# A change to a kernel

A Trainium2 kernel in Tile. Each change is traced through the code before it is run; then its result is given, and at the end why.

## The inputs

From the reference program:

~~~python
D_MODEL = 1024
BATCH = 1
SEQ = 1024
DEPTH = 1
DEC_BATCH = 8
DEC_SEQ = 8
PAST_LEN = 2048
PAGE_SIZE = 128
SSM_WIDTH = D_MODEL // 2
SSM_GROUP = 16
SSM_GROUPS = SSM_WIDTH // SSM_GROUP
SSM_STATE = 64
DT_MIN = 0.001
DT_MAX = 0.1
N_HEADS = 8
Q_LORA = 384
KV_LORA = 256
QK_NOPE = 64
QK_ROPE = 32
QK_HEAD = QK_NOPE + QK_ROPE
V_HEAD = 64
ROPE_THETA = 10000.0
ATTN_SCALE = QK_HEAD ** -0.5
Q_BLOCK = 128
D_FF = ((8 * D_MODEL // 3 + 255) // 256) * 256
PLE_DIM = 256
EPS = 1e-6
SPLIT_POINTS = (SSM_WIDTH,
                SSM_WIDTH + Q_LORA,
                SSM_WIDTH + Q_LORA + KV_LORA,
                SSM_WIDTH + Q_LORA + KV_LORA + QK_ROPE,
                SSM_WIDTH + Q_LORA + KV_LORA + QK_ROPE + D_MODEL)
D_IN = SPLIT_POINTS[-1] + D_MODEL
kernel_name = 'hybrid_s5_mla_decoder_step'
_first_inputs = setup_inputs
_narrow_inputs = setup_inputs
~~~

The reference program's inputs, by name, type and shape:

~~~text
x_prompt: float32 [1, 1024, 1024]
x_sample: float32 [8, 8, 1024]
p_prompt: float32 [1, 1, 1024, 256]
p_sample: float32 [1, 8, 8, 256]
cache_ckv: float32 [1, 160, 128, 256]
cache_kpe: float32 [1, 160, 128, 32]
state_ssm_re: float32 [1, 8, 32, 64]
state_ssm_im: float32 [1, 8, 32, 64]
page_table: int32 [8, 16]
norm_attn_g: float32 [1, 1024]
w_in: float32 [1, 1024, 3232]
q_norm_g: float32 [1, 384]
w_uq: float32 [1, 384, 8, 96]
kv_norm_g: float32 [1, 256]
w_uk: float32 [1, 256, 8, 64]
w_uv: float32 [1, 256, 8, 64]
q_norm_nope_g: float32 [1, 64]
q_norm_rope_g: float32 [1, 16]
k_norm_nope_g: float32 [1, 64]
k_norm_rope_g: float32 [1, 16]
ssm_lam_re: float32 [1, 32, 64]
ssm_lam_im: float32 [1, 32, 64]
ssm_log_dt: float32 [1, 32]
ssm_b_re: float32 [1, 32, 64, 16]
ssm_b_im: float32 [1, 32, 64, 16]
ssm_c_re: float32 [1, 32, 16, 64]
ssm_c_im: float32 [1, 32, 16, 64]
ssm_d: float32 [1, 512]
w_glu: float32 [1, 512, 512]
w_branch_a: float32 [1, 512, 1024]
w_branch_b: float32 [1, 512, 1024]
w_out: float32 [1, 1024, 1024]
norm_ffn_g: float32 [1, 1024]
w_gate: float32 [1, 1024, 2816]
w_up: float32 [1, 1024, 2816]
w_down: float32 [1, 2816, 1024]
norm_ple_g: float32 [1, 1024]
w_ple_gate: float32 [1, 1024, 1024]
w_ple: float32 [1, 256, 1024]
~~~

## The kernel

This version passes the check below. Parts that the changes do not touch are left out, as marked.

~~~python
import math
from collections import deque
from contextlib import ExitStack
import numpy as np
import concourse.bass as bass
import concourse.tile as tile
from concourse import mybir
from concourse._compat import with_exitstack
F32 = mybir.dt.float32
F32R = mybir.dt.float32r
I32 = mybir.dt.int32
AF = mybir.ActivationFunctionType
ALU = mybir.AluOpType
AX = mybir.AxisListType
PSUM = bass.MemoryType.PSUM
DRAM = bass.MemoryType.DRAM
SEQ = 1024
NB = 8
NQ = 8
NS = NB * NQ
NT = SEQ + NS
CH = ((0, 368), (368, 728), (728, 1088))
TOK = [128 * i for i in range(8)] + [NT - 128]
NTT = 9
NCHK = NT // 8
NPC = SEQ // 8
NH = 8
NPAGE = 16
NBLK = NPAGE + 1
REC = 672
FT = 22
FBLK = (4, 4, 4, 4, 3, 3)
EPS = 1e-6
SCALE = 96 ** -0.5
NEG = -1e30
MAGIC = 12582912.0
TWO_PI = 6.283185005187988
N_SLOTS = 38
WRB = 2
SW0 = 11
WT = (5, 1, 6, 4, 9, 3, 1, 17, 11)
PVLAG = 3
WQ0 = 7
WS = 1
KY = (1, 2, 1, 2)
VQ = 1
SY = (2, 1, 2, 5, 3, 2)
SQE = 1
DPW = (6, 8, 4)
ZPRE = 10
CY = (1.5,)
CW = (1, 1, 2, 4, 3, 2, 1, 2, 2, 2, 3)
QKLAG = 2
WC = (4.5, 0.5, 0, 1)
ULAG = 2
AY = (5, 1, 1)
PPS = 2
QKORD = (7, 6, 5, 4, 2, 3, 1, 0)
PTN = 4
NYP = (1, 2, 2)
ORD = 'stp'
PPG = 4
LY = (1,)
LV = 2
PSL = 2
PLD = 9
NLAG = 3
NRING = 4
NLD = 2
HT2 = NT // 2
HT4 = NT // 4
U_FF = 53
U_DN = U_FF + 2 * (FT - 1)
PROD = ((1, "a", 1), (2, "b", 1), (6, "a", 0), (7, "a", 0), (5, "c", 1), (3, "c", 0), (4, "a", 0))
class Arena:
    def __init__(self, pool, n):
        self.q = deque()
        self.total = 0
        self.tags = {}
        self.live = {}
        self.n = 0
        self.grow(pool, n)
    def get(self, shape, dt=F32, name="t"):
        if not self.q:
            raise RuntimeError("arena full: " + " ".join(sorted(self.live.values())))
        tag = self.q.popleft()
        self.n += 1
        nm = f"{name}_{self.n}"
        t = tag[0].tile(list(shape), dt, name=nm, tag=tag[1])
        self.tags[id(t)] = (tag, t)
        self.live[id(t)] = name
        return t
    def free(self, *ts):
        for t in ts:
            if isinstance(t, (list, tuple)):
                self.free(*t)
                continue
            tag, _ = self.tags.pop(id(t))
            del self.live[id(t)]
            self.q.append(tag)
    def grow(self, pool, n):
        for i in range(n):
            self.q.append((pool, f"s{self.total + i}"))
        self.total += n
def f(ap):
    return ap.bitcast(F32)
@with_exitstack
def body(ctx, tc, I, O):
    nc = tc.nc
    V, A, G, PE, SP = nc.vector, nc.scalar, nc.gpsimd, nc.tensor, nc.sync
    ctx.enter_context(tc.manual_schedule())
    cp = ctx.enter_context(tc.tile_pool(name="const", bufs=1))
    wp = ctx.enter_context(tc.tile_pool(name="wp", bufs=2))
    dr = ctx.enter_context(tc.tile_pool(name="dram", bufs=1, space=DRAM))
    cnt = [0]
    def T(pool, shape, dt=F32, name="c", tag=None, **k):
        cnt[0] += 1
        nm = f"{name}{cnt[0]}"
        return pool.tile(list(shape), dt, name=nm, tag=tag or nm, **k)
    cst = T(cp, list(I["cst"].shape), name="cst")
    col = 0
    def cslice(n):
        nonlocal col
        s = cst[:, col:col + n]
        col += n
        return s
# ... lines 127 to 147 left out
    NU = wsrc.shape[0]
    raws, his, los = {}, {}, {}
    nxt = {"load": 0, "split": 0, "blk": 0, "end": U_FF}
    def w_load():
        u = nxt["load"]
        if u < nxt["end"] and u < nxt["split"] + WRB:
            raws[u] = T(wp, [128, 8, 128], F32, "wr", tag="wr", bufs=WRB)
            SP.dma_start(raws[u], wsrc[u])
            nxt["load"] = u + 1
# ... lines 157 to 169 left out
    def w_block():
        b = nxt["blk"]
        nxt["blk"] = b + 1
        u, i = divmod(b, 8)
        if i == 0:
            while nxt["split"] <= min(u + 1, nxt["end"] - 1):
                w_split()
        return his[u][:, i, :], los[u][:, i, :]
    def w_unit():
        nxt["blk"] = -(-nxt["blk"] // 8) * 8
        w = w_block()
        u = nxt["blk"] // 8
        nxt["blk"] += 7
        return his[u].rearrange("p b c -> p (b c)"), los[u].rearrange("p b c -> p (b c)")
    side = []
    def spawn(gen, wait=0):
        side.append([gen, wait])
    def tick(n=1):
        for s in list(side):
            s[1] -= n
            if s[1] <= 0:
                try:
                    s[1] = next(s[0]) or 1
                except StopIteration:
                    side.remove(s)
    def drain():
        while side:
            tick(1000)
    sb = ctx.enter_context(tc.tile_pool(name="sb", bufs=1))
    S = Arena(sb, N_SLOTS)
    def split(hi, lo, x, g=None, leng=None):
        if g is None:
            A.activation(hi, x, AF.Copy)
            (leng or V).tensor_tensor(lo, x, f(hi), op=ALU.subtract)
        else:
            A.activation(hi, x, AF.Copy, scale=g)
            V.scalar_tensor_tensor(lo, x, g, f(hi), op0=ALU.mult, op1=ALU.subtract)
    def mm3(ps, xh, xl, first, last, w=None, chunks=CH, tk=True):
        wh, wl = w or w_block()
        for j, (a, b) in enumerate(((wh, xh), (wh, xl), (wl, xh))):
            for c, (c0, c1) in enumerate(chunks):
                PE.matmul(ps[c][:, :c1 - c0], a, b[:, c0:c1], start=first and j == 0, stop=last and j == 2)
        if tk:
            tick()
    def rsqrt(out, x, n, t1, t2):
        V.tensor_scalar(t1, x, 1.0 / n, EPS, op0=ALU.mult, op1=ALU.add)
        V.tensor_scalar(out.bitcast(I32), t1.bitcast(I32), -0.5, 1597463007.0, op0=ALU.mult, op1=ALU.add)
        for _ in range(3):
            V.tensor_tensor(t2, out, out, op=ALU.mult)
            V.scalar_tensor_tensor(t2, t2, -0.5, t1, op0=ALU.mult, op1=ALU.mult)
            V.scalar_tensor_tensor(out, t2, 1.5, out, op0=ALU.add, op1=ALU.mult)
    def small(shape, dt=F32):
        return T(cp, shape, dt, "sm", tag="sm%d" % int(np.prod(shape[1:])), bufs=2 if np.prod(shape[1:]) > 200 else 4)
    def token_sums(x, y=1):
        yield y
        p = m1()
        for t in range(NTT):
            PE.matmul(p[:, t * 2:t * 2 + 2], x[:, TOK[t]:TOK[t] + 128], ones[:, 0:2], start=True, stop=True)
        S.free(x)
        return p[:, :NTT * 2].rearrange("p (t n) -> p t n", n=2)
    def run(gen):
        try:
            while True:
                next(gen)
        except StopIteration as e:
            return e.value
    def row_bcast(psget, cols, out):
        for t0, t1 in ((0, 4), (4, 8), (8, 9)):
            p = psget()
            for t in range(t0, t1):
                PE.transpose(p[:, (t - t0) * 128:(t - t0 + 1) * 128], cols[:, t:t + 1].to_broadcast([128, 128]), ident)
            if t0 < 8:
                A.activation(out[:, t0 * 128:t1 * 128], p, AF.Copy)
            else:
                A.activation(out[:, 1024:1088], p[:, 64:128], AF.Copy)
    def stats(acc, n, out, rb, y=(1, 1, 2)):
        if len(acc) > 1:
            V.tensor_tensor(acc[0], acc[0], acc[1], op=ALU.add)
            S.free(acc[1])
        yield y[0]
        p = yield from token_sums(acc[0], y[1])
        rsqrt(out, p[:, :, 0], n, small([128, NTT]), small([128, NTT]))
        yield y[2]
        row_bcast(m1, out, rb)
    def sum_squares(k, x, acc):
        if k < 2:
            A.activation(acc[k], x, AF.Square)
        else:
            s = S.get([128, NT], name="sq")
            A.activation(s, x, AF.Square)
            V.tensor_tensor(acc[k % 2], acc[k % 2], s, op=ALU.add)
            S.free(s)
# ... lines 262 to 268 left out
    pM = ctx.enter_context(tc.tile_pool(name="psM", bufs=1, space=PSUM))
    psA = tc.tile_pool(name="psA", bufs=1, space=PSUM)
    pA = psA.__enter__()
    mi = [0]
    def d3():
        return [T(pA, [128, 512], F32, "d", tag="d", bufs=6) for _ in range(3)]
    def m1(tag=None):
        mi[0] += 1
        return T(pM, [128, 512], F32, "m", tag=tag or ("mA", "mB")[mi[0] % 2])
    onesr = T(cp, [128, 8], F32R, name="onesr")
    ind8r = T(cp, [128, 32], F32R, name="ind8r")
# ... lines 280 to 299 left out
    def u_raw(m):
        t = S.get([128, NT], name="ur")
        for c, (c0, c1) in enumerate(CH):
            A.activation(t[:, c0:c1], ps2[m][c][:, :c1 - c0], AF.Copy)
        uraw.append(t)
# ... lines 305 to 332 left out
    def mtile(evac):
        ps = d3()
        for k in range(8):
            mm3(ps, xh[k], xl[k], k == 0, k == 7)
        evac(ps)
    def ev_gate(m, dst):
        def ev(ps):
            t = S.get([128, NT], name="gt")
            for c, (c0, c1) in enumerate(CH):
                V.tensor_tensor(t[:, c0:c1], ps[c][:, :c1 - c0], Rb[:, c0:c1], op=ALU.mult)
            A.activation(t, t, AF.Sigmoid)
            G.dma_start(dst[m], t)
            S.free(t)
        return ev
    def u_store(m, src):
        t = S.get([128, 8, NCHK], name="u")
        for c, (c0, c1) in enumerate(CH):
            V.tensor_tensor(t[:, :, c0 // 8:c1 // 8].rearrange("p s j -> p j s"),
                            src[c].rearrange("p (j s) -> p j s", s=8),
                            Rb[:, c0:c1].rearrange("p (j s) -> p j s", s=8), op=ALU.mult)
        G.dma_start(uS[m].rearrange("p (s j) -> p s j", s=8), t)
        S.free(t)
    def ev_u(m):
        def ev(ps):
            if m == 2:
                for i in range(2):
                    u_store(i, [uraw[i][:, c0:c1] for c0, c1 in CH])
                    S.free(uraw[i])
            u_store(m, [ps[c][:, :c1 - c0] for c, (c0, c1) in enumerate(CH)])
        return ev
    Cab = S.get([128, 2, 32, 16], name="Cab")
    SP.dma_start(Cab, I["Cab"])
    SM = {}
    def ssm_tables():
# ... lines 367 to 369 left out
        def tiny(dt=F32):
            tn[0] += 1
            if dt is F32:
                return tp[(tn[0] - 1) // 32][:, (tn[0] - 1) % 32, :]
            return T(cp, [128, 32], dt, "tr")
        def tt(a, b, op, out=None):
            o = tiny() if out is None else out
            V.tensor_tensor(o, a, b, op=op)
            return o
        def frac(p):
            k = tiny()
            V.tensor_scalar(k, p, MAGIC, MAGIC, op0=ALU.add, op1=ALU.subtract)
            return tt(p, k, ALU.subtract)
        def fine_exp(out, x, sh):
            b = [S.get(sh, name="fe") for _ in range(4)]
            ki = S.get(sh, I32, name="fi")
            y, k, r, p = b
            V.tensor_scalar(y, x, -87.0, 88.0, op0=ALU.max, op1=ALU.min)
            V.tensor_scalar(k, y, 1.4426950408889634, MAGIC, op0=ALU.mult, op1=ALU.add)
            V.tensor_scalar(k, k, MAGIC, None, op0=ALU.subtract)
# ... lines 390 to 412 left out
        def ts(a, c):
            o = tiny()
            V.tensor_scalar(o, a, c, None, op0=ALU.mult)
            return o
# ... lines 417 to 422 left out
        V.tensor_scalar(t1h, tot, 3072.0, 3072.0, op0=ALU.add, op1=ALU.subtract)
# ... lines 424 to 431 left out
        def wrap():
            V.tensor_scalar(kk, ph, MAGIC, MAGIC, op0=ALU.add, op1=ALU.subtract)
            V.tensor_tensor(ph, ph, kk, op=ALU.subtract)
# ... lines 435 to 440 left out
        V.tensor_tensor(ph, ph, kk2, op=ALU.add)
# ... lines 442 to 444 left out
        V.tensor_scalar(ph2, ph, 0.25, None, op0=ALU.add)
        V.tensor_scalar(kk2, ph2, MAGIC, MAGIC, op0=ALU.add, op1=ALU.subtract)
        V.tensor_tensor(ph2, ph2, kk2, op=ALU.subtract)
# ... lines 448 to 462 left out
        V.tensor_scalar(Prs, Pr, sgn, None, op0=ALU.mult)
        V.tensor_scalar(Pin, Pi, -1.0, None, op0=ALU.mult)
        V.tensor_scalar(PiS, Pi, nsgn, None, op0=ALU.mult)
# ... lines 466 to 475 left out
        V.tensor_scalar(f2, fi, nsgn, None, op0=ALU.mult)
# ... lines 477 to 479 left out
        BB = S.get([128, 2, 32, 16], name="BB")
# ... lines 481 to 490 left out
    def ssm_block(q):
# ... lines 492 to 498 left out
        X = [S.get([128, 4, 9, 16], name="X") for _ in range(2)]
# ... lines 500 to 508 left out
        Y = S.get([128, 8, 8, 16], name="Y")
# ... lines 510 to 513 left out
        V.tensor_tensor(Y, Y, Y2, op=ALU.add)
# ... lines 515 to 518 left out
        for hf in range(2):
            kp = S.get([16, 4, 240], name="kp")
            G.memset(kp[:, :, 0:112], 0.0)
            p = m1()
            for i in range(4):
                g = 4 * hf + i
# ... lines 525 to 530 left out
            if WS & 1:
                yield 1
            p = m1()
            for i in range(4):
                PE.transpose(p[:, i * 128:(i + 1) * 128], Y[:, 4 * hf + i].rearrange("p s c -> p (s c)"), ident)
# ... lines 536 to 546 left out
        V.tensor_tensor(Tc, Ac, Bc, op=ALU.mult)
        V.tensor_tensor(t1, As, Bs, op=ALU.mult)
        V.tensor_tensor(Tc, Tc, t1, op=ALU.subtract)
        yield 1
        V.tensor_tensor(Ts, As, Bc, op=ALU.mult)
        V.tensor_tensor(t2, Ac, Bs, op=ALU.mult)
        V.tensor_tensor(Ts, Ts, t2, op=ALU.add)
# ... lines 554 to 558 left out
        for g in range(0, 8, 3):
            n = min(3, 8 - g)
            p = m1()
            for i in range(n):
                PE.matmul(p[:, i * NCHK:(i + 1) * NCHK], Mi[:, g + i, :], ug[:, g + i, :], start=True, stop=True)
# ... lines 564 to 567 left out
        yield WT[3]
        f3 = lambda x: x.rearrange("p g a b -> p g (a b)")
        vp = v[:, :, 0:NPC]
        def rot(src):
            V.tensor_tensor(f3(t1), src, f3(Tc), op=ALU.mult)
            V.tensor_tensor(f3(t2)[0:64], src[64:128], f3(Ts)[64:128], op=ALU.mult)
            V.tensor_tensor(f3(t2)[64:128], src[0:64], f3(Ts)[0:64], op=ALU.mult)
        rot(vp)
        V.tensor_tensor(t1, t1, t2, op=ALU.add)
# ... lines 577 to 592 left out
        V.tensor_tensor(e1, e1, e2, op=ALU.add)
# ... lines 594 to 597 left out
        for g in range(0, 8, 3):
            n = min(3, 8 - g)
            p = m1()
            for i in range(n):
                o = p[:, i * NCHK:(i + 1) * NCHK]
# ... lines 603 to 628 left out
    def ssm_all():
        yield from ssm_tables()
        for q in range(4):
            yield from ssm_block(q)
        S.free(SM["st"], SM["ct"], SM["pw"], SM["pw2"], SM["BB"], spA, Cab)
        SP.dma_start(O["ssm"], fin)
# ... lines 635 to 642 left out
    def ev_kv(ps):
        t = S.get([128, NT], name="kvr")
        for c, (c0, c1) in enumerate(CH):
            V.tensor_tensor(t[:, c0:c1], ps[c][:, :c1 - c0], Rb[:, c0:c1], op=ALU.mult)
        kvr.append(t)
    def ev_kr(ps):
        for j in range(2):
            t = S.get([48, NT], name="kpr")
            for c, (c0, c1) in enumerate(CH):
                V.tensor_tensor(t[:, c0:c1], ps[c][64 * j:64 * j + 48, :c1 - c0], Rb[64 * j:64 * j + 48, c0:c1],
                                op=ALU.mult)
            kpr.append(t)
# ... lines 655 to 673 left out
    def q_stats():
        pq = yield from token_sums(qacc[0], 3)
        r2 = small([128, NTT])
        V.tensor_tensor(r2, Rt, Rt, op=ALU.mult)
        V.tensor_tensor(r2, r2, pq[:, :, 0], op=ALU.mult)
        rsqrt(F1, r2, 384, small([128, NTT]), small([128, NTT]))
        V.tensor_tensor(F1, F1, Rt, op=ALU.mult)
        V.tensor_tensor(F2, F1, F1, op=ALU.mult)
# ... lines 682 to 686 left out
    def kv_latent():
# ... lines 688 to 694 left out
        for k in range(2):
# ... lines 696 to 704 left out
            yield 2
            pc = m1()
            PE.transpose(pc[:, 0:128], c[:, NT - 128:NT], ident)
            kc = slice(128 * k, 128 * k + 128)
# ... lines 709 to 713 left out
    KR = {}
# ... lines 715 to 721 left out
        V.tensor_tensor(r, x, cs[0], op=ALU.mult)
        G.tensor_tensor(sw, sw, cs[1], op=ALU.mult)
        yield 2
        V.tensor_tensor(r, r, sw, op=ALU.add)
# ... lines 726 to 759 left out
    def head_sums(sqs, out, y):
# ... lines 761 to 768 left out
        yield y
        p = m1()
        for t in range(NTT):
            PE.transpose(p[:, t * 8:(t + 1) * 8], row[:, TOK[t]:TOK[t] + 128], ident[0:8, 0:8])
# ... lines 773 to 777 left out
    def sq_split(x, ind):
        k = x.shape[0]
        hl = [S.get([k, NT], F32R, "sq") for _ in range(2)]
        split(hl[0], hl[1], x)
        S.free(x)
        sqs.extend((y, ind) for y in hl)
# ... lines 784 to 799 left out
    def k_rows():
        for t0 in (0, 4):
            p = m1()
            for t in range(4):
                PE.transpose(p[0:8, t * 128:(t + 1) * 128], rk[:, t0 + t, :], ident)
            cs = slice(t0 * 128, t0 * 128 + 512)
            split(rkr[0][:, cs], rkr[1][:, cs], p[0:8])
    def rk_rows(t0, hx):
        p = m1()
        for j in range(2):
            PE.matmul(p, hx, rkr[j][:, t0 * 128:t0 * 128 + 512], start=j == 0, stop=j == 1)
        return p
    def k_scale(m):
        for t0 in (0, 4):
            cs = slice(t0 * 128, t0 * 128 + 512)
            V.tensor_tensor(Kraw[m][:, cs], Kraw[m][:, cs], rk_rows(t0, hxr[:, 128 * m:128 * m + 128]), op=ALU.mult)
    def k_rope(r):
        x = S.get([128, SEQ], name="kr")
        for t0 in (0, 4):
            cs = slice(t0 * 128, t0 * 128 + 512)
            V.tensor_tensor(x[:, cs], kgt[:, cs], rk_rows(t0, hxr[:, 256 * r:256 * r + 256:2]), op=ALU.mult)
        yield 1
        h = S.get([128, SEQ], F32R, "krh")
        l = S.get([128, SEQ], F32R, "krl")
        split(h, l, x)
        for i, y in enumerate((h, l)):
            SP.dma_start(krS[i, r], f(y))
        S.free(x, h, l)
    Qraw = []
    HT = {}
# ... lines 830 to 837 left out
        V.scalar_tensor_tensor(Ql, q, g_qnope, f(Qh), op0=ALU.mult, op1=ALU.subtract)
# ... lines 839 to 843 left out
        (G if m else V).tensor_tensor(Kl, kk, f(Kh), op=ALU.subtract)
# ... lines 845 to 863 left out
    def k_side():
        yield from head_sums(sqs, ssk, KY[0])
        rsqrt(rk, ssk, 96, small([128, NTT, 8]), small([128, NTT, 8]))
        yield KY[1]
        k_rows()
# ... lines 869 to 878 left out
    def first_pair():
        while not Qraw or not {"qrope", "k0"} <= flags:
            yield 1
        yield from pair_prep(0)
        flags.add("prep")
# ... lines 884 to 925 left out
    V.tensor_tensor(ssq, ssq, F2[:, :, None].to_broadcast(b98), op=ALU.mult)
    rsqrt(rq, ssq, 96, small([128, NTT, 8]), small([128, NTT, 8]))
    V.scalar_tensor_tensor(rq, rq, SCALE, F1[:, :, None].to_broadcast(b98), op0=ALU.mult, op1=ALU.mult)
    nrq = T(cp, [128, NTT, 8], name="nrq")
    V.tensor_scalar(nrq, rq, -1.0, None, op0=ALU.mult)
    psA.__exit__(None, None, None)
    psC = tc.tile_pool(name="psC", bufs=1, space=PSUM, reuse_waits="tile")
# ... lines 933 to 935 left out
    def p_set(j):
        P = [S.get([128, 1024], name="P") for _ in range(4)]
        Pa.append(P)
        Pt.append([P[0][:, 0:128], P[1][:, 0:256], P[2][:, 0:384], Px[:, 512 * j:512 * j + 512], P[2][:, 384:1024],
                   P[1][:, 256:1024], P[0][:, 128:1024], P[3][:, 0:1024]])
    p_set(0)
    idr = T(cp, [128, 128], F32R, name="idr", tag="idr")
    A.activation(idr, ident, AF.Copy)
    cmr = T(cp, [128, 128], F32R, name="cmr", tag="cmr")
    A.activation(cmr, cmask, AF.Copy)
    Vt = []
    wuvh, wuvl = (w.rearrange("p (k c) -> p k c", k=2) for w in w_unit())
    def values(t):
        p = T(pC, [128, 512], F32, "PT", tag="PT", bufs=2)
        for k in range(2):
            for j, (a, b) in enumerate(((ch, wuvh), (ch, wuvl), (cl, wuvh))):
                PE.matmul(p, a[k][:, t * 128:(t + 1) * 128], b[:, k, :], start=k == 0 and j == 0, stop=k == 1 and j == 2)
        v = S.get([128, 8, 128], F32R, "V")
        Vt.append(v)
        yield
        pv = p.rearrange("p (h d) -> p h d", h=8)
        A.activation(v[:, :, 0:64], pv, AF.Copy)
        V.tensor_tensor(v[:, :, 64:128], pv, f(v)[:, :, 0:64], op=ALU.subtract)
    ptn = [0]
    def qk(h, i):
        Qh, Ql, Kh, Kl = HT[h]
        n = (i + 1) * 128
        s = T(pC, [128, 1024], F32, "S", tag="S", bufs=2)
        q0 = i * 128
        for c0 in range(0, n, 512):
            c1 = min(n, c0 + 512)
            for j, (a, b) in enumerate(((Qh, Kh), (Qh, Kl), (Ql, Kh))):
                PE.matmul(s[:, c0:c1], a[0:96, q0:q0 + 128], b[0:96, c0:c1], start=j == 0, stop=j == 2 and c1 < n)
        PE.matmul(s[:, q0:q0 + 128], idr, cmr, start=False, stop=True)
        sm = T(cp, [128, 4], F32, "sm4", tag="sm4", bufs=8)
        V.tensor_reduce(sm[:, 0:1], s[:, :n], axis=AX.X, op=ALU.max)
        V.tensor_tensor(sm[:, 1:2], sm[:, 0:1], nrq[:, i, h:h + 1], op=ALU.mult)
        for _ in range(QKLAG):
            yield
        P = Pt[h % 2][i]
        A.activation(P, s[:, :n], AF.Exp, bias=sm[:, 1:2], scale=rq[:, i, h:h + 1], accum_out=sm[:, 2:3])
        V.reciprocal(sm[:, 3:4], sm[:, 2:3])
        G.tensor_scalar(P, P, sm[:, 3:4], 1.0, op0=ALU.mult, op1=ALU.mult)
    outs = {}
    def pv(h, g, kt):
        last = 4 * g + 3
        if kt == 0:
            outs[g] = m1("mA" if g == 1 else "mB")
        o = outs[g]
        c0 = max(kt - 4 * g, 0) * 128
        if h == NH - 1 and kt % 2:
            p = T(pC, [128, 1024], F32, "S", tag="S", bufs=2)[:, 0:512]
        else:
            p = T(pC, [128, 512], F32, "PT", tag="PT", bufs=2)
        for i in range(max(kt, 4 * g), last + 1):
            j = (i - 4 * g) * 128
            PE.transpose(p[:, j:j + 128], Pt[h % 2][i][:, kt * 128:(kt + 1) * 128], ident)
        hl = ptb[ptn[0] % PTN]
        ptn[0] += 1
        split(hl[:, 0, c0:], hl[:, 1, c0:], p[:, c0:])
        for _ in range(PVLAG):
            yield
        for j in range(2):
            PE.matmul(o[:, c0:], Vt[kt][:, h, :], hl[:, j, c0:], start=kt == 0 and j == 0, stop=kt == last and j == 1)
        if kt == last:
            yield
            t = S.get([64, 2, 512], name="bo")
            A.activation(t[:, 0], o[64:128], AF.Copy)
            V.tensor_tensor(t[:, 1], o[0:64], t[:, 0], op=ALU.add)
            SP.dma_start(boS[h // 2][64 * (h % 2):64 * (h % 2) + 64, g * 512:(g + 1) * 512], t[:, 1])
            S.free(t)
    def window(h):
        qs_ = [(3 * n + WC[0], qk(h + 1, n)) for n in QKORD] if h + 1 < NH else []
        ps_ = []
        for g in (1, 0):
            for kt in range(4 * g + 4):
                ps_.append((1.7 * (4 - max(kt - 4 * g, 0)) + WC[1], g, kt))
        ps_ = [(c, pv(h, g, kt)) for c, g, kt in ps_] if h >= 0 else [(24, values(t)) for t in range(8)]
        qt, pt_ = sum(c for c, _ in qs_) or 1, sum(c for c, _ in ps_) or 1
        qd = pd = 0.0
        while qs_ or ps_:
            if h < 0:
                if "prep" not in flags and not ps_:
                    tick()
                    continue
                isq = qs_ and "prep" in flags and (not ps_ or len(qs_) * VQ >= len(ps_))
            else:
                isq = qs_ and (not ps_ or (qd + qs_[0][0] * WC[2]) / qt <= (pd + ps_[0][0] * WC[3]) / pt_)
            if isq:
                c, g = qs_.pop(0)
                qd += c
            else:
                c, g = ps_.pop(0)[0:2]
                pd += c
            next(g)
            step()
            active.append(g)
            tick()
    active = deque()
    def step():
        for _ in range(len(active)):
            x = active.popleft()
            if next(x, active) is not active:
                active.append(x)
    npool = I["recT"].shape[0] // 128
    recN, recT = (I[k].rearrange("(n p) r -> n p r", p=128) for k in ("recN", "recT"))
    pti = T(cp, [1, 128], I32, name="pti")
    SP.dma_start(pti, I["pt"])
    NP = NB * NPAGE
    rawT, rawN = {}, {}
    ldn = [0]
    def page_load(n):
        while ldn[0] < min(n, NP):
            p = ldn[0]
            ldn[0] += 1
            reg = SP.value_load(pti[0:1, p:p + 1], min_val=0, max_val=npool - 1)
            if p % 2 == 0:
                rawT[p // 2] = S.get([128, 2, 416], name="rawT")
            if p % 4 == 0:
                rawN[p // 4] = S.get([128, 4, 256], name="rawN")
            SP.dma_start(rawT[p // 2][:, p % 2], recT[bass.ds(reg, 1)].rearrange("o p r -> (o p) r"))
            SP.dma_start(rawN[p // 4][:, p % 4], recN[bass.ds(reg, 1)].rearrange("o p r -> (o p) r"))
    def d_prep():
        wuk = S.get([128, 2, 512], name="wuk")
        SP.dma_start(wuk, I["wuk"])
        wT = [S.get([64, 4, 256], name="wukT") for _ in range(2)]
        for i in range(2):
            SP.dma_start(wT[i], I["wukT"][:, 4 * i:4 * i + 4])
        page_load(4)
        knew = T(cp, [128, 128], F32R, name="knew")
        A.activation(knew, kst, AF.Copy)
        V.tensor_tensor(knew[64:128], kst[64:128], f(knew)[64:128], op=ALU.subtract)
        p = T(pC, [128, 1024], F32, "S", tag="S", bufs=2)[:, 0:512]
        for h in range(NH):
            PE.transpose(p[:, h * 64:(h + 1) * 64], rq[64:128, 8, h:h + 1].to_broadcast([64, 128]), ident[64:128, 64:128])
        V.scalar_tensor_tensor(qs, qs, g_k96, p[0:96].rearrange("p (h t) -> p h t", h=8), op0=ALU.mult, op1=ALU.mult)
        yield DPW[1]
        qtil = S.get([128, 2, NB, NH, NQ], name="qtil")
        p2 = T(pC, [128, 1024], F32, "S", tag="S", bufs=2)
        for k in range(2):
            p = p2[:, 512 * k:512 * k + 512]
            for h in range(NH):
                PE.matmul(p[:, h * 64:h * 64 + 64], wT[h // 4][:, h % 4, k * 128:(k + 1) * 128], qs[0:64, h, :],
                          start=True, stop=True)
            yield 1
        for k in range(2):
            p = p2[:, 512 * k:512 * k + 512]
            A.activation(qtil[:, k].rearrange("p b h q -> p h b q"), p.rearrange("p (h b q) -> p h b q", h=8, b=8), AF.Copy)
        S.free(wT)
        wuA = S.get([128, 2, 2, 256], F32R, name="wuA")
        split(wuA[:, :, 0], wuA[:, :, 1], wuk[:, :, 0:256])
        yield 1
        WB = [S.get([128, 2, 384], F32R, "WB") for _ in range(2)]
        for k in range(2):
            split(WB[k][:, 0, 64:320], WB[k][:, 1, 64:320], wuk[:, k, 256:512])
        S.free(wuk)
        yield 1
        qrf = S.get([32, NB, NH, NQ], name="qrf")
        G.tensor_copy(qrf.rearrange("p b h q -> p h b q"), qs[64:96].rearrange("p h (b q) -> p h b q", b=8))
        qrs = S.get([128, NB, 64], F32R, name="qrs")
        qf = qrf.rearrange("p b h q -> p b (h q)")
        G.tensor_copy(qrs[0:32], qf)
        G.tensor_tensor(qrs[32:64], qf, f(qrs)[0:32], op=ALU.subtract)
        G.tensor_copy(qrs[64:96], f(qrs)[0:32])
        G.tensor_copy(qrs[96:128], f(qrs)[32:64])
        S.free(qrf)
        DP.update(wuA=wuA, WB=WB, qtil=qtil, qrs=qrs, knew=knew)
        yield DPW[2]
        DP.update(olat=S.get([128, 2, NH, NB, NQ], name="olat"))
        page_load(8)
        for g in range(PSL):
            pair_split(g)
    ppn = []
    tts, kss_ = {}, {}
    st_ = {}
    DP = {}
    nat, fold2 = [], []
    def nat_ring():
        A.activation(cnat[:, 0, 256:258], ones[:, 0:2], AF.Copy)
        for _ in range(NRING):
            n = S.get([128, 2, 2, 258], F32R, "nat")
            nat.append(n)
            for i in range(2):
                A.activation(n[:, 0, i, 256:258], ones[:, 0:2], AF.Copy)
        fold2.append(T(cp, [128, 128], name='fold2', tag='kst'))
        for i in range(2):
            V.tensor_copy(fold2[0][:, 64 * i:64 * i + 64], fold)
    def chain(b, q=1):
        s, ms, kss, _ = st_.pop(b)
        r, t1, t2 = (T(cp, [128, NPAGE, 8], name="rs", tag="rs%d" % i) for i in range(3))
        V.tensor_tensor(ms, ms, kss[:, :, None].to_broadcast([128, NPAGE, 8]), op=ALU.add)
        V.tensor_scalar(t1, ms, 1.0 / 96, EPS, op0=ALU.mult, op1=ALU.add)
        V.tensor_scalar(r.bitcast(I32), t1.bitcast(I32), -0.5, 1597463007.0, op0=ALU.mult, op1=ALU.add)
        for i in range(3):
            if i:
                yield CW[i - 1] * q
            V.tensor_tensor(t2, r, r, op=ALU.mult)
            V.scalar_tensor_tensor(t2, t2, -0.5, t1, op0=ALU.mult, op1=ALU.mult)
            V.scalar_tensor_tensor(r, t2, 1.5, r, op0=ALU.add, op1=ALU.mult)
        sv = s[:, 0:NPAGE].rearrange("p b (h q) -> p (b h) q", h=8)
        V.tensor_tensor(sv, sv, r.rearrange("p b h -> p (b h)")[:, :, None].to_broadcast([128, NPAGE * 8, 8]), op=ALU.mult)
        yield CW[2] * q
        mx = small([128, 64])
        V.tensor_reduce(mx, s.rearrange("p b c -> p c b"), axis=AX.X, op=ALU.max)
        yield CW[3] * q
        p = m1("mA")
        PE.transpose(p[0:64, 0:128], mx, ident)
        m2 = small([64, 1])
        V.tensor_reduce(m2, p[0:64, 0:128], axis=AX.X, op=ALU.max)
        yield CW[4] * q
        p = m1("mA")
        PE.transpose(p[:, 0:64], m2.to_broadcast([64, 128]), ident[0:64, 0:64])
        V.tensor_tensor(s, s, p[:, None, 0:64].to_broadcast([128, NBLK, 64]), op=ALU.subtract)
        yield CW[5] * q
        A.activation(s, s, AF.Exp)
        yield CW[6]
        PP = []
        def weights(j):
            PP.append(S.get([128, 8, 128], F32R, "PP"))
            split(PP[j][:, :, 0:64], PP[j][:, :, 64:128], s[:, 8 * j:8 * j + 8], leng=G)
        weights(0)
        pn = ppn[b % 2]
        split(pn[:, 0:64], pn[:, 64:128], s[:, 16])
        yield CW[7]
        o = T(pD, [128, 512], F32, "c", tag="c", bufs=1) if b in (0, 2, 4) else m1("mB")
        def pv(i):
            if i < NPAGE:
                st, mv = PP[i // 8][:, i % 8], nat[(8 * b + i // 2) % NRING][:, :, i % 2]
            else:
                st, mv = pn, cnat
            for j in range(2):
                n = 258 - 2 * j
                PE.matmul(o[:, 0:n], st, mv[:, j, 0:n], start=i == 0 and j == 0, stop=i == NBLK - 1 and j == 1)
        for g in range(8 + NLAG):
            if g < 8:
                n = nat[(8 * b + g) % NRING]
                x = rawN[4 * b + g // 2][:, 2 * (g % 2):2 * (g % 2) + 2]
                split(n[:, 0, :, 0:256], n[:, 1, :, 0:256], x, leng=V if q > 1 and g % LV else G)
                if g % 2:
                    S.free(rawN.pop(4 * b + g // 2))
            if g == PPG:
                weights(1)
                S.free(s)
            if g >= NLAG:
                pv(2 * (g - NLAG))
                pv(2 * (g - NLAG) + 1)
                if g == NLAG + 3:
                    S.free(PP[0])
                if b == NB - 1 and g - NLAG >= 8 - NRING:
                    S.free(nat[(8 * b + g - NLAG) % NRING])
            yield LY[g % len(LY)] if q > 1 else NYP[g % len(NYP)]
        pv(NPAGE)
        S.free(PP[1])
        dn = small([128, 2])
        V.tensor_copy(dn, o[:, 256:258])
        yield CW[8]
        p = m1("mA")
        PE.matmul(p[:, 0:2], fold2[0], dn, start=True, stop=True)
        rs = small([128, 1])
        V.reciprocal(rs, p[:, 0:1])
        yield CW[9]
        ob = small([128, 256])
        A.activation(ob, o[:, 0:256], AF.Copy, scale=rs)
        yield CW[10]
        p = m1("mA")
        for k in range(2):
            PE.matmul(p[:, k * 64:(k + 1) * 64], ob[:, k * 128:(k + 1) * 128], fold, start=True, stop=True)
        A.activation(DP["olat"][:, :, :, b, :], p[:, 0:128].rearrange("p (k h q) -> p k h q", k=2, h=8), AF.Copy)
    def pair_split(g):
        if g >= NP // 2:
            return
        b, i = divmod(2 * g, NPAGE)
        ra = rawT.pop(g)
        t = S.get([128, 2, 2, 256], F32R, "T")
        split(t[:, 0], t[:, 1], ra[:, :, 0:256])
        if i == 0:
            s = S.get([128, NBLK, 64], name="s")
            sk = small([128, 64])
            SP.dma_start(sk, I["smask"][:, 64 * b:64 * b + 64])
            st_[b] = (s, T(cp, [128, NPAGE, 8], name="ms", tag="ms", bufs=2), small([128, NPAGE]), sk)
            cs = slice(320 * (b % 2), 320 * (b % 2) + 64)
            for k in range(2):
                w = DP["WB"][k]
                split(w[:, 0, cs], w[:, 1, cs], DP["qtil"][:, k, b].rearrange("p h q -> p (h q)"))
        if g % 2 == 0:
            kss_[g // 2] = S.get([128, 4, 128], F32R, "ks")
        ks, kr = kss_[g // 2][:, 2 * (g % 2):2 * (g % 2) + 2], ra[:, :, 288:416]
        A.activation(ks, kr, AF.Copy)
        V.tensor_tensor(ks[64:128], kr[64:128], f(ks)[64:128], op=ALU.subtract)
        kq = T(cp, [128, 2, 32], name="kq", tag="kq", bufs=2)
        for j in range(2):
            A.activation(kq[:, j], ra[:, j, 256:288], AF.Square, accum_out=st_[b][2][:, i + j:i + j + 1])
        S.free(ra)
        tts[g] = t
    for h in range(-1, NH):
        if h == NH - 2:
            spawn(d_prep(), DPW[0])
        if h == NH - 1:
            S.free(Pa[0])
        window(h)
        if h < 0:
            drain()
            S.free(ch, cl)
            p_set(1)
            ptb.extend(S.get([128, 2, 512], F32R, "pt") for _ in range(PTN))
        if h + 1 < NH:
            S.free(HT[h + 1])
        if h < 5 and h % 2:
            spawn(pair_prep((h + 1) // 2 + 1), 1)
    while active:
        step()
    drain()
    S.free(Vt, Pa[1], Px, ptb)
    psC.__exit__(None, None, None)
    psD = tc.tile_pool(name="psD", bufs=1, space=PSUM, reuse_waits="tile")
    pD = psD.__enter__()
    def score(b, th, tl, kk, pa=None):
        p = T(pD, [128, 512], F32, "b", tag="b", bufs=3)
        wc = slice(64 * (b % 2), 64 * (b % 2) + 320)
        wq = slice(320 * (b % 2), 320 * (b % 2) + 64)
        qc = slice(256 * (b % 2), 256 * (b % 2) + 64)
        for k in range(2):
            for j, (a, w) in enumerate(((th, 0), (th, 1), (tl, 0))):
                first = k == 0 and j == 0
                st = a[:, k * 128:(k + 1) * 128]
                if pa is not None:
                    PE.matmul(pa, st, wuA[:, k, w], start=first, stop=k == 1 and j == 2)
                    PE.matmul(p[:, 0:320], st, WB[k][:, w, wc], start=first, stop=False)
                else:
                    PE.matmul(p[:, qc], st, WB[k][:, w, wq], start=first, stop=False)
        PE.matmul(p[:, qc], kk, qrs[:, b], start=False, stop=True)
        return p[:, qc], p[:, 64 - 64 * (b % 2):320 - 64 * (b % 2)]
    pas = {}
    def page(n):
        b, i = divmod(n, NPAGE)
        s, ms, _, sk = st_[b]
        t, ks = tts[n // 2], kss_[n // 4]
        if n % 2 == 0:
            pas[0] = T(pD, [128, 512], F32, "a", tag="a", bufs=2)
        pa = pas[0][:, 256 * (n % 2):256 * (n % 2) + 256]
        pq, pk = score(b, t[:, 0, i % 2], t[:, 1, i % 2], ks[:, i % 4], pa)
        if i % 2 == 1:
            S.free(tts.pop(n // 2))
        if i % 4 == 3:
            S.free(kss_.pop(n // 4))
        yield
        sq = sqb[n % 4]
        A.activation(sq[:, 0], pa, AF.Square)
        A.activation(sq[:, 1], pk, AF.Square)
        V.tensor_reduce(ms[:, i], sq.rearrange("p a (h d) -> p (a h) d", d=64), axis=AX.X, op=ALU.add)
        A.activation(s[:, i], pq, AF.Copy)
        if i == NPAGE - 1:
            pq, _ = score(b, cnew[:, 0].rearrange("p k t -> p (k t)"), cnew[:, 1].rearrange("p k t -> p (k t)"), knew)
            sv = s[:, 16].rearrange("p (h q) -> p h q", h=8)
            V.tensor_tensor(sv, pq.rearrange("p (h q) -> p h q", h=8),
                            rk[:, 8, :, None].to_broadcast([128, 8, 8]), op=ALU.mult)
            V.tensor_tensor(s[:, 16], s[:, 16], sk, op=ALU.add)
            spawn(chain(b) if b < NB - 1 else last_chain(), 1)
    zh, zl, bh, bl = [], [], [], []
    def load_split(src, hs, ls, n, nk=4):
        xs = []
        for k in range(nk):
            xs.append(S.get([128, NT], name="x"))
            SP.dma_start(xs[k], src[k])
        yield n
        for k in range(nk):
            hs.append(S.get([128, NT], F32R, "h"))
            ls.append(S.get([128, NT], F32R, "l"))
            split(hs[k], ls[k], xs[k])
            S.free(xs[k])
            yield 1
    peS = T(dr, [8, 128, NT], name="peS")
    def last_chain():
        yield from chain(NB - 1, CY[0])
        yield from d_end()
    def d_end():
        olat = DP["olat"]
        wuv = S.get([128, 2, 512], name="wuv")
        SP.dma_start(wuv, I["wuv"])
        yield 3
        p = m1()
        for h in range(NH):
            for k in range(2):
                PE.matmul(p[0:64, h * 64:(h + 1) * 64], wuv[:, k, h * 64:(h + 1) * 64],
                          olat[:, k, h].rearrange("p b q -> p (b q)"), start=k == 0, stop=k == 1)
        bos = S.get([64, 512], name="bos")
        A.activation(bos, p[0:64], AF.Copy)
        for h in range(NH):
            SP.dma_start(bx[h // 2][64 * (h % 2):64 * (h % 2) + 64, SEQ:NT], bos[:, h * 64:(h + 1) * 64])
        S.free(bos, wuv, olat)
        yield 3
        for k in range(4):
            split(bh[k][:, SEQ:NT], bl[k][:, SEQ:NT], bx[k][:, SEQ:NT])
        S.free(bx)
    bx = []
    def b_load():
        for k in range(4):
            bx.append(S.get([128, NT], name="x"))
            SP.dma_start(bx[k][:, 0:SEQ], boS[k][:, 0:SEQ])
        yield 6
        for k in range(4):
            bh.append(S.get([128, NT], F32R, "h"))
            bl.append(S.get([128, NT], F32R, "l"))
            split(bh[k][:, 0:SEQ], bl[k][:, 0:SEQ], bx[k][:, 0:SEQ])
            yield 2
    ppn.extend(T(cp, [128, 128], F32R, name="ppn", tag=t) for t in ("idr", "cmr"))
    wuA, WB, qrs, knew = (DP[k] for k in ("wuA", "WB", "qrs", "knew"))
    sqt = [S.get([128, 2, 2, 256], name="sqd") for _ in range(2)]
    nat_ring()
    sqb = [x[:, i] for x in sqt for i in range(2)]
    for n in range(NP):
        page_load(n + PLD)
        g = page(n)
        next(g)
        for o in ORD:
            if o == "p" and n % 2 == 0 or o == "P" and n % 2 == 1:
                pair_split(n // 2 + PSL)
            if o == "s":
                step()
            if o == "t":
                tick()
        active.append(g)
        if n == NP - ZPRE:
            spawn(load_split(zS, zh, zl, 2), 1)
    step()
    S.free(sqt, wuA, WB, DP["qtil"], qrs)
    spawn(b_load(), 14)
    psD.__exit__(None, None, None)
    psE = tc.tile_pool(name="psE", bufs=1, space=PSUM, reuse_waits="tile")
    pA = psE.__enter__()
    ah, al = [], []
    for m in range(4):
        z = S.get([128, NT], name="z")
        SP.dma_start(z, zS[m])
        ps = d3()
        for k in range(4):
            mm3(ps, zh[k], zl[k], k == 0, k == 3)
        s = S.get([128, NT], name="s")
        h = S.get([128, NT], F32R, "ah")
        l = S.get([128, NT], F32R, "al")
        for c, (c0, c1) in enumerate(CH):
            A.activation(s[:, c0:c1], ps[c][:, :c1 - c0], AF.Sigmoid)
        V.tensor_tensor(s, s, z, op=ALU.mult)
        split(h, l, s)
        ah.append(h)
        al.append(l)
        S.free(s, z)
    S.free(zh, zl)
    def branch(m, xh_, xl_, gsrc, ps=None):
        gate = S.get([128, NT], name="gate")
        SP.dma_start(gate, gsrc[m])
        if ps is None:
            ps = d3()
            for k in range(4):
                mm3(ps, xh_[k], xl_[k], k == 0, k == 3)
        for c, (c0, c1) in enumerate(CH):
            V.tensor_tensor(gate[:, c0:c1], ps[c][:, :c1 - c0], gate[:, c0:c1], op=ALU.mult)
        return gate
    two = [d3(), d3()]
    ws = [w_block() for _ in range(8)]
    for k, m in [(k, m) for m in range(2) for k in range(3)] + [(3, 0), (3, 1)]:
        mm3(two[m], ah[k], al[k], k == 0, k == 3, w=ws[4 * m + k])
    for m in range(8):
        t = branch(m, ah, al, gaS, two[m] if m < 2 else None)
        G.dma_start(maS[m], t)
# ... lines 1401 to 1408 left out
        V.tensor_tensor(t, t, ma, op=ALU.add)
# ... lines 1410 to 1419 left out
    def sumsq(k, x, e):
        if k < 2:
            a = S.get([128, NT], name="acc")
            A.activation(a, x, AF.Square)
            acc.append(a)
        else:
            s = S.get([128, NT], name="sq")
            A.activation(s, x, AF.Square)
            a = acc[k % 2 if len(acc) > 1 else 0]
            e.tensor_tensor(a, a, s, op=ALU.add)
            S.free(s)
# ... lines 1431 to 1455 left out
    def x_load(n):
        for _ in range(n):
            xr.append(S.get([128, NT], name="x"))
            SP.dma_start(xr[-1], xS[len(xr) - 1])
# ... lines 1460 to 1467 left out
    def first_mm():
        ps = d3()
        for k in range(8):
            mm3(ps, uh[k], ul[k], k == 0, k == 7)
        return ps
    def first_scaled(ps, t):
        for c, (c0, c1) in enumerate(CH):
            V.tensor_tensor(t[:, c0:c1], ps[c][:, :c1 - c0], Rb[:, c0:c1], op=ALU.mult)
    def first_norm(m):
        V.scalar_tensor_tensor(xr[m], xr[m], g_ffn[:, m:m + 1], Rb, op0=ALU.mult, op1=ALU.mult)
# ... lines 1478 to 1489 left out
    V.tensor_tensor(gt_, gt_, ut_, op=ALU.mult)
# ... lines 1491 to 1494 left out
    def ff_load(t, what="gu"):
        if t < FT:
            if "g" in what:
                rg[t] = T(wp, [128, 8, 128], F32, "rg", tag="wr", bufs=WRB)
                SP.dma_start(rg[t], wsrc[U_FF + 2 * t - 2])
            if "u" in what:
                ru[t] = T(wp, [128, 8, 128], F32, "ru", tag="wh")
                SP.dma_start(ru[t], wsrc[U_FF + 2 * t - 1])
# ... lines 1503 to 1507 left out
        def put(i, x):
            w = W[t, i] = S.get([128, 2, 4, 128], F32R, "w")
            split(w[:, 0], w[:, 1], x)
# ... lines 1511 to 1521 left out
        V.tensor_tensor(a21, a11, a21, op=ALU.subtract)
# ... lines 1523 to 1538 left out
        def hi(i, x):
            o = S.get([128, 2, HT2], F32R, "o")
            A.activation(o[:, 0], x, AF.Copy)
            ops[i].append(o)
        def lo(i, p, x):
            o = ops[i][p]
            V.tensor_tensor(o[:, 1], x, f(o)[:, 0], op=ALU.subtract)
# ... lines 1546 to 1582 left out
    def upto(gen, i):
        while next(gen) != i:
            pass
# ... lines 1586 to 1614 left out
    def h_load(d):
        ts = range(f0s[d], f0s[d] + FBLK[d])
        x = [S.get([128, NT], name="hx") for _ in ts]
        for i, t in enumerate(ts):
            SP.dma_start(x[i], hS[t])
        yield 6
        for i, t in enumerate(ts):
            hh[t] = S.get([128, NT], F32R, "hh")
            hl[t] = S.get([128, NT], F32R, "hl")
            split(hh[t], hl[t], x[i])
            S.free(x[i])
            yield 2
    for t in range(1, FT):
        start, last = t == 1, t == FT - 1
        bank = {}
        for i in "abc":
            bank[i] = [T(pA, [128, 512], F32, "d", tag="d", bufs=6)[:, 0:HT4] for _ in range(2)]
        a, b, c_ = bank["a"], bank["b"], bank["c"]
        P = S.get([128, 2, HT2], name="P")
# ... lines 1634 to 1667 left out
            def prepare():
                if start:
                    if n < 3:
                        next(wts)
                        upto(toks, PROD[n + 4][0])
                    for _ in range((0, 0, 0, 2, 1, 1, 2)[n]):
                        next(wnext, 0)
                elif n == 0:
                    next(wts, 0)
                else:
                    next(wnext, 0)
# ... lines 1679 to 1708 left out
    def norm_in(k, x, g):
        h = S.get([128, NT], F32R, "xh")
        l = S.get([128, NT], F32R, "xl")
        split(h, l, x, g[:, k:k + 1])
        xh.append(h)
        xl.append(l)
        sumsq(k, x, V if k > 5 else G)
# ... lines 1716 to 1736 left out
    def pe_load():
        if len(pe) < 8:
            t = S.get([128, NT], name="pe")
            SP.dma_start(t, peS[len(pe)])
            pe.append(t)
    def gate_mm(m):
        ps = d3()
        for k in range(8):
            mm3(ps, xh[k], xl[k], k == 0, k == 7)
        return ps
# ... lines 1747 to 1768 left out
def _consts():
# ... lines 1770 to 1789 left out
    cols.append(np.tile(j[None], (128, 1)))
    cols.append(p[:, None])
    m = np.full((128, NB, NH, NQ), NEG)
    for b in range(NB):
        for t in range(NQ):
            m[64 + b * NQ + t, b, :, t:] = 0.0
    cst = np.concatenate(cols, 1).astype(np.float32)
    pos = np.concatenate([np.arange(SEQ), np.tile(2048 + np.arange(NQ), NB)]).astype(np.float32)
    inv = np.float32(10000.0) ** (-np.arange(16, dtype=np.float32) / np.float32(16))
    ang = (pos[:, None] * inv[None, :]).astype(np.float64)
    cos = np.tile(np.cos(ang).T, (8, 1)).astype(np.float32)
    sin = np.tile(np.sin(ang).T, (8, 1)).astype(np.float32)
    hexp = (np.arange(8)[:, None] == np.arange(512)[None] // 64).astype(np.float32)
    return cst, np.stack([cos, sin]), m.reshape(128, -1).astype(np.float32), hexp
def _blocks(w, ncols=128):
    k, m = w.shape
    return w.reshape(k // 128, 128, m // 128, 128).transpose(2, 0, 1, 3).reshape(-1, 128, 128)
def _pack(i):
# ... lines 1808 to 1842 left out
    a["wukT"] = np.ascontiguousarray(i["w_uk"][0].transpose(2, 1, 0))
    g = lambda n: i[n][0]
    cols = [g("norm_attn_g").reshape(8, 128).T, g("norm_ffn_g").reshape(8, 128).T, g("norm_ple_g").reshape(8, 128).T,
            g("q_norm_g").reshape(3, 128).T, g("kv_norm_g").reshape(2, 128).T]
# ... lines 1847 to 1850 left out
    cols.append(np.tile(qr_g, 8)[:, None])
    cols.append(np.tile(kr_g, 8)[:, None])
    cols.append(np.tile(g("q_norm_nope_g"), 2)[:, None])
    cols.append(np.tile(g("k_norm_nope_g"), 2)[:, None])
    cols.append(g("ssm_d").reshape(4, 128).T)
    a["gains"] = np.ascontiguousarray(cat(cols, 1))
    dup = lambda x, y: cat([x, y], 0)
    lr, li = g("ssm_lam_re").T, g("ssm_lam_im").T
    ld = np.tile(g("ssm_log_dt")[None, :], (128, 1))
# ... lines 1860 to 1871 left out
    kT = np.tile(kp.transpose(0, 2, 1), (1, 4, 1))
# ... lines 1873 to 1875 left out
_DRAM_OUTS = {"y": (8, 128, NT), "ckv": (2, 128, NT), "kpe": (2, 16, NT), "ssm": (128, 32, 9)}
def kernel(**inputs):
# ... lines 1878 to 1881 left out
    for name, a in _pack(inputs).items():
        arrays[f"in_{name}_dram"] = a
        ins[name] = nc.dram_tensor(f"in_{name}_dram", a.shape, mybir.dt.from_np(a.dtype), kind="ExternalInput").ap()
    for name, shape in _DRAM_OUTS.items():
        outs[name] = nc.dram_tensor(f"out_{name}_dram", shape, F32, kind="ExternalOutput").ap()
# ... lines 1887 to 1894 left out
    c = np.ascontiguousarray
    return (c(y[:SEQ])[None], c(y[SEQ:]).reshape(NB, NQ, 1024),
            c(ckv[:SEQ])[None, None], c(kpe[:SEQ])[None, None],
            c(re[:1])[None], c(im[:1])[None],
            c(ckv[SEQ:]).reshape(1, NB, NQ, 256), c(kpe[SEQ:]).reshape(1, NB, NQ, 32),
            c(re[1:])[None], c(im[1:])[None])
~~~

## The check

Each version is built for the chip and then run in the instruction-level simulator with its race detector on. The run must end, and the outputs must be finite and agree with the reference within bounds. A version can fail by a data race, a semaphore race, a deadlock, NaN or inf, wrong values, a read of memory that it has not written, or a refusal by the build. The simulator fills memory that was never written with NaN and refuses most reads of bytes that still belong to an earlier tile. Tile gives a tile its slot at its first write; tiles of one tag take their slots in the order in which the code first writes them, while other ready work may be reordered; a deadlock over slots is found when the kernel is built.

## Change 1, to the kernel above

~~~diff
--- before.py
+++ after.py
@@ -1136,7 +1136,11 @@
         V.tensor_tensor(sv, sv, r.rearrange("p b h -> p (b h)")[:, :, None].to_broadcast([128, NPAGE * 8, 8]), op=ALU.mult)
         yield CW[2] * q
         mx = small([128, 64])
-        V.tensor_reduce(mx, s.rearrange("p b c -> p c b"), axis=AX.X, op=ALU.max)
+        mx1 = small([128, 64])
+        V.tensor_reduce(mx1, s[:, 8:NBLK].rearrange("p b c -> p c b"), axis=AX.X, op=ALU.max)
+        yield q
+        V.tensor_reduce(mx, s[:, 0:8].rearrange("p b c -> p c b"), axis=AX.X, op=ALU.max)
+        V.tensor_tensor(mx, mx, mx1, op=ALU.max)
         yield CW[3] * q
         p = m1("mA")
         PE.transpose(p[0:64, 0:128], mx, ident)
@@ -1157,7 +1161,10 @@
         pn = ppn[b % 2]
         split(pn[:, 0:64], pn[:, 64:128], s[:, 16])
         yield CW[7]
-        o = T(pD, [128, 512], F32, "c", tag="c", bufs=1) if b in (0, 2, 4) else m1("mB")
+        bank_c = lambda: T(pD, [128, 512], F32, "c", tag="c", bufs=1)
+        bank_b = lambda: m1("mB")
+        o = (bank_c if b in (0, 2, 4) else bank_b)()
+        other = bank_b if b in (0, 2, 4) else bank_c if b < NB - 1 else (lambda: m1("mA"))
         def pv(i):
             if i < NPAGE:
                 st, mv = PP[i // 8][:, i % 8], nat[(8 * b + i // 2) % NRING][:, :, i % 2]
@@ -1189,7 +1196,7 @@
         dn = small([128, 2])
         V.tensor_copy(dn, o[:, 256:258])
         yield CW[8]
-        p = m1("mA")
+        p = other()
         PE.matmul(p[:, 0:2], fold2[0], dn, start=True, stop=True)
         rs = small([128, 1])
         V.reciprocal(rs, p[:, 0:1])
@@ -1197,7 +1204,7 @@
         ob = small([128, 256])
         A.activation(ob, o[:, 0:256], AF.Copy, scale=rs)
         yield CW[10]
-        p = m1("mA")
+        p = other()
         for k in range(2):
             PE.matmul(p[:, k * 64:(k + 1) * 64], ob[:, k * 128:(k + 1) * 128], fold, start=True, stop=True)
         A.activation(DP["olat"][:, :, :, b, :], p[:, 0:128].rearrange("p (k h q) -> p k h q", k=2, h=8), AF.Copy)
~~~

### Trace

1. The hunks, in the diff's order.
   - Hunk 1: the max over `s` splits in two. A second `small([128, 64])` (tag `sm64`, bufs 4) is added, with `yield q` between the reduces and a `tensor_tensor` max.
   - Hunk 2: `o` keeps its bank choice. `other` is `mB` for b 0, 2, 4; tag `c` of `pD` for b 1, 3, 5, 6; `mA` for b 7.
   - Hunk 3: the 2-column `fold2` result moves from `mA` to `other()`.
   - Hunk 4: the final `fold` result moves from `mA` to `other()`.

2. Hunk 1, values. `mx1` covers blocks 8..16 (NBLK is 17) and `mx` covers 0..7. The max joins all 17 blocks, each read once. Block 16 was written by `V.tensor_tensor(s[:, 16], s[:, 16], sk, op=ALU.add)` before `spawn(chain(b)...)`. Both inputs of the new max are SBUF fp32 `[128, 64]` tiles starting at partition 0, which is legal on VectorE. The same-engine read after write is covered because Tile generates the semaphores. The value is unchanged.

3. Hunk 1, slots of `sm64`. The other user of the tag in this phase is `sk`, written by `pair_split` when i is 0. It runs two pairs ahead, at n = 16b − 4, and is last read at the second half of page 16b+15. In first-write order the tag sees sk0, sk1, mx1(0), mx(0), sk2, mx1(1), mx(1), sk3. With four slots, sk2 takes over sk0, whose reader is already issued. At most sk(b+1), mx1 and mx are live together, with sk(b+2) a possible fourth. This closes.

4. Timing of a chain, needed for the banks. `for o in ORD` with 'stp' gives one `tick()` per page. Page 15's second half runs in `step()` at n = 16 and spawns chain 0 with wait 1; the tick of n = 16 starts it. So chain b starts at tick T = 16(b+1).
   - The yields before `o` are 1, 1, 2, the new 1, 4, 3, 2, 1, 2, so `g` = 0 runs at T+17.
   - NYP (1, 2, 2) then puts g = 3, the first `pv`, at T+22, and g = 10 at T+33.
   - `pv(NPAGE)` and the `dn` copy run at T+35, the first `other()` at T+37, `ob` at T+39 and the second `other()` at T+42.
   - A chain lasts 42 ticks and a new one starts every 16, so chains overlap.

5. Does the extra tick overflow the 38-slot arena? The visible long-lived slots in the page loop are sqt 2, wuA 1, WB 2, qtil, qrs, olat 1 each and nat 4, which is 12. In steady state, at n ≡ 0 mod 16, rawN holds 11, `s` 3 and PP 2. The `pair_split` there holds rawT 3, T 3 and ks 2 at once. The sum is 36. Around n = 120 to 122, with the four `x` tiles and the first h/l tiles, the sum reaches 37. The printed lines show no overflow.

6. The nat ring. All full chains for b < 7 shift by the same tick. The relation between the writer of `nat[(8b+g) % 4]` in chain b+1 (first at T+33 of chain b, its own +17 plus 16) and the last `pv` of chain b (g = 10, also T+33) is as before. Side-list order runs chain b first, so each reader is issued before the writer that follows it. This closes.

7. The first `other()` of chain 0. T is 16, so it comes at tick 53 in `mB`. Chain 1 starts at 32. It calls `m1("mB")` for its `o` at tick 49, but the first write of that tile is the `pv` at tick 54. A slot is given at the first write, so the `fold2` matmul at 53 takes `mB` first. `V.reciprocal(rs, p[:, 0:1])` reads it in the same tick, and `o` of chain 1 follows at 54. This access closes.

8. The second `other()` of chain 0 comes at tick 58, again in `mB`. Who holds `mB` then? Chain 1's `o` was first written at tick 54 (32+22). It is still accumulating: its g = 5 is at 57, g = 6 at 59, g = 10 at 65 and `pv(NPAGE)` at 67. Its last read is `A.activation(ob, o[:, 0:256], AF.Copy, scale=rs)` at tick 71. The tag comes from `pM`, opened with `bufs=1`, so there is one slot.

9. Could another order free the slot? The chain 0 matmul into the new `mB` tile must wait for the release of chain 1's `o`, which depends on all its accessors, the `ob` read included. That read needs chain 1's remaining `PE.matmul(o[:, 0:n], ...)`, and these are issued on TensorE after the tick-58 matmul. The body runs under `tc.manual_schedule()`. The Trainium skill's TensorE page says matmuls start and complete in program order; only LDWEIGHTS is pulled ahead. The waiting matmul therefore stands before the matmuls it waits for. The cycle is closed, whatever the other engines do.

10. Does the opposite parity escape? Chain 1's second `other()` is at 32+42 = 74 in tag `c`, `bufs=1`. Chain 2's `o` is in `c`, first written at 48+22 = 70 and read until 87. It is the same cycle. The earlier lines put this small result in `mA`, which no `o` occupies, so the change itself introduces the conflict.

11. Chains 5 and 6. Chain 5 starts at 96, so its first `other()` is at tick 133, after the page loop's last tick, 127. By then `psD.__exit__(None, None, None)` has run, and `T(pD, ...)` asks a closed pool whose six banks went to `psE`. This is a second fault, later in program order. How the builder treats such a request is not shown. Chain 7's `mA` has no such problem.

12. Weighing. The values of hunk 1 hold and its tiles fit. The certain and earliest fault is the one in steps 8 and 9: a one-slot PSUM tag is requested on TensorE while another chain's accumulation in it still has matmuls queued behind. This does not depend on data or engine speed. The use of `pD` after its exit comes behind it and could show as a refusal if the builder rejects it during tracing. The forecast is a slot deadlock, expected at build time.

Verdict before the run: it deadlocks (chance of passing: 3 in 100).

### Result

The version was refused by the build.

~~~text
AssertionError: assertion failed: !self.released
  line 192, in tick: s[1] = next(s[0]) or 1
  line 1199, in chain: p = other()
  line 1164, in <lambda>: bank_c = lambda: T(pD, [128, 512], F32, "c", tag="c", bufs=1)
  line 119, in T: return pool.tile(list(shape), dt, name=nm, tag=tag or nm, **k)
~~~

## Trying a fix

Step 11 found it: `!self.released` is psD's closed pool; kernel line 1199 is chain 5's first `other()`, line 1164 its `bank_c`, line 192 the tick, 119 `T`'s `pool.tile`. Chain 6 would repeat it. The slot cycle of steps 8 to 10 lies behind; both need mending.

~~~diff
--- before.py
+++ after.py
@@ -1164,6 +1164,8 @@
         bank_c = lambda: T(pD, [128, 512], F32, "c", tag="c", bufs=1)
         bank_b = lambda: m1("mB")
-        o = (bank_c if b in (0, 2, 4) else bank_b)()
-        other = bank_b if b in (0, 2, 4) else bank_c if b < NB - 1 else (lambda: m1("mA"))
+        own = bank_c if b in (0, 2, 4) else bank_b
+        o = own()
+        other = bank_b if b in (0, 2, 4) else bank_c if b < 5 else (lambda: m1("mA"))
+        final = own if b < 5 else other
         def pv(i):
             if i < NPAGE:
@@ -1205,5 +1207,5 @@
         A.activation(ob, o[:, 0:256], AF.Copy, scale=rs)
         yield CW[10]
-        p = other()
+        p = final()
         for k in range(2):
             PE.matmul(p[:, k * 64:(k + 1) * 64], ob[:, k * 128:(k + 1) * 128], fold, start=True, stop=True)
~~~

Chains 5 to 7 use `mA`, so psD is untouched after its exit. For chains 0 to 4, `other()` at T+37 precedes the next `o` at T+38. `final()` at T+42 follows their own `ob` read at T+39 and precedes that bank's next user at T+53; chain 4 ends at 122. An odd number of `m1` calls disappears, which swaps later tags. Left-out lines after tick 133, with chain 7 two ticks later, remain the risk; a pass is likely. Chance of passing: 86 in 100.

The patched version passed the check.

The run confirms that the patch cures the refusal; it was not run on a chip. It does not prove the first try's "both need mending": no run showed the slot cycle, and the message neither confirms nor refutes it. Chains 0 to 4 keep their small results out of `mA`. Chains 5 and 6 give that up and return to `mA`; chain 7 was there already. No other printed place needs mending.

## Why change 1 failed

The rule comes from the message: no tile may be requested from a pool already released. Before the change both small results came from `m1("mA")`, whose pool `pM` stays open, and of the chains only 0, 2 and 4 asked `pD` for a tile, all inside the page loop. The patch sends chains 5 and 6 back to that open pool.

On a chip. The build refuses this version, so no program exists and nothing reaches a chip.

The trace in hindsight. Step 11 found the real fault with the right tick, but left it at "How the builder treats such a request is not shown". Step 12 then ranked the slot cycle of steps 8 and 9 as "the certain and earliest fault". That ranking is the false step. `bank_c` calls `pool.tile` as the Python code runs, so a request to a pool after `psD.__exit__` can fail at that line, whereas a slot cycle concerns the instruction order that the traced body leaves. Having the earlier tick does not make a fault met first.

The cycle was never reached by a run. Its counts (54, 58, 67, 71) recount correctly, but step 9 calls it closed on the ground that TensorE keeps the code's order. The check says that other ready work may be reordered, and what `tc.manual_schedule()` fixes is not printed, so "closed" and "certain" claim more than is shown. The patched version does not have it: for b < 5 the second small result goes into the chain's own bank, after its `o` was read and before the bank's next user, and for b >= 5 both go into `mA`.

To carry over. When a change delays a tile request in a generator or moves it to another pool, count the tick at which each instance reaches it against the exit of the pool it asks. A request that can fail at its own call while the code is traced ranks above a slot cycle judged from the finished order.
